# A change to a kernel

A Trainium2 kernel in raw Bass for eight cores. Each change is traced through the code before it is run; then its result is given, and at the end why.

## The inputs

From the reference program:

~~~python
D_MODEL = 1024
BATCH = 32
SEQ = 256
DEPTH = 1
DEC_BATCH = 4
DEC_SEQ = 2048
PAST_LEN = 256
GRID_W = 64
D_MIX = D_MODEL
M_HEADS = 4
M_HEAD_DIM = 128
M_WIDTH = M_HEADS * M_HEAD_DIM
M_CHUNK = 64
A_HEADS = 8
A_NOPE = 64
A_ROPE = 32
A_QK = A_NOPE + A_ROPE
A_VDIM = 64
A_WIDTH = A_HEADS * A_VDIM
Q_LORA = 384
KV_LORA = 256
ROPE_BASE = 10000.0
D_FF = 4 * D_MODEL
EPS = 1e-6
Q_BLOCK = 128
IN_SIZES = (M_WIDTH, M_WIDTH, M_WIDTH, M_WIDTH, 4 * M_HEADS, Q_LORA, KV_LORA, A_ROPE)
N_IN = 4 * M_WIDTH + 4 * M_HEADS + Q_LORA + KV_LORA + A_ROPE
def setup_inputs(seed: int = 0) -> dict:
    key = jax.random.key(seed)
    ks = jax.random.split(key, 32)
    f32 = jnp.float32
    def nrm(k, shape, s):
        return s * jax.random.normal(k, shape, f32)
    L = DEPTH
    i_bias = nrm(ks[20], (L, 2, 1, M_HEADS), 0.1)
    f_bias = jnp.linspace(3.0, 6.0, M_HEADS, dtype=f32) + nrm(ks[21], (L, 2, 1, M_HEADS), 0.1)
    return {
        "x_prompt": nrm(ks[0], (BATCH, SEQ, D_MODEL), 1.0),
        "x_sample": nrm(ks[1], (DEC_BATCH, DEC_SEQ, D_MODEL), 1.0),
        "cache_mla_ckv": nrm(ks[2], (DEC_BATCH, L, PAST_LEN, KV_LORA), 1.0),
        "cache_mla_krope": nrm(ks[3], (DEC_BATCH, L, PAST_LEN, A_ROPE), 1.0),
        "state_mlstm_C": nrm(ks[4], (DEC_BATCH, L, 2, M_HEADS, M_HEAD_DIM, M_HEAD_DIM), 0.05),
        "state_mlstm_n": nrm(ks[5], (DEC_BATCH, L, 2, M_HEADS, M_HEAD_DIM), 0.5),
        "state_mlstm_m": jax.random.uniform(ks[6], (DEC_BATCH, L, 2, M_HEADS), f32, -1.0, 2.0),
        "c": nrm(ks[7], (DEC_BATCH, D_MODEL), 1.0),
        "c_ctx": nrm(ks[8], (D_MODEL,), 1.0),
        "norm1_g": 1.0 + nrm(ks[9], (L, D_MODEL), 0.02),
        "norm2_g": 1.0 + nrm(ks[10], (L, D_MODEL), 0.02),
        "w_ada": nrm(ks[11], (L, D_MODEL, 6 * D_MODEL), 0.5 * D_MODEL ** -0.5),
        "b_ada": nrm(ks[12], (L, 6 * D_MODEL), 0.02),
        "w_in": nrm(ks[13], (L, D_MODEL, N_IN), D_MODEL ** -0.5),
        "mlstm_gate_b": jnp.concatenate([i_bias, f_bias], axis=2).reshape(L, 4 * M_HEADS),
        "mlstm_norm_g": 1.0 + nrm(ks[14], (L, M_WIDTH), 0.02),
        "q_lora_g": 1.0 + nrm(ks[15], (L, Q_LORA), 0.02),
        "kv_lora_g": 1.0 + nrm(ks[16], (L, KV_LORA), 0.02),
        "w_q_up": nrm(ks[17], (L, Q_LORA, A_HEADS * A_QK), Q_LORA ** -0.5),
        "w_kv_up": nrm(ks[18], (L, KV_LORA, A_HEADS * (A_NOPE + A_VDIM)), KV_LORA ** -0.5),
        "q_head_g": 1.0 + nrm(ks[19], (L, A_QK), 0.02),
        "k_head_g": 1.0 + nrm(ks[22], (L, A_QK), 0.02),
        "w_out": nrm(ks[23], (L, D_MIX, D_MODEL), D_MIX ** -0.5),
        "w_mlp_up": nrm(ks[24], (L, D_MODEL, D_FF), D_MODEL ** -0.5),
        "w_mlp_down": nrm(ks[25], (L, D_FF, D_MODEL), D_FF ** -0.5),
    }
~~~

## The kernel

This version passes the check below. Parts that the changes do not touch are left out, as marked.

~~~python
import numpy as np
from contextlib import ExitStack
import concourse.bass as bass
import concourse.mybir as mybir
from concourse.bass_utils import run_bass_kernel_spmd
F32 = mybir.dt.float32
BF16 = mybir.dt.bfloat16
AF = mybir.ActivationFunctionType
ALU = mybir.AluOpType
AX = mybir.AxisListType
EPS = 1e-6
NEG = -30000.0
# ... lines 13 to 19 left out
    def of(self, *name):
        return self.sem, self.at.get(name, 0)
# ... lines 22 to 26 left out
    def wait_ge(self, sem, value):
        if value > self.seen.get(id(sem), 0):
            self.eng.wait_ge(sem, value)
            self.seen[id(sem)] = value
class Ring:
    def __init__(self, tiles, where):
        self.tiles, self.where, self.k = tiles, where, 0
        self.freed = [None] * len(tiles)
    def take(self, name, sig, *event):
        i = self.k % len(self.tiles)
        self.k += 1
        before = self.freed[i]
        self.freed[i] = (sig, event)
        self.where[name] = self.tiles[i]
        return self.tiles[i], (before[0].of(*before[1]) if before else (None, 0))
# ... lines 42 to 45 left out
        ring.freed = self.freed[i:i + 1]
# ... lines 47 to 62 left out
def emit(nc, tables):
# ... lines 64 to 106 left out
    at_pe, at_act, at_dve, at_pool = signal("at_pe"), signal("at_act"), signal("at_dve"), signal("at_pool")
    ml_pe, ml_act, ml_dve, ml_pool = signal("ml_pe"), signal("ml_act"), signal("ml_dve"), signal("ml_pool")
# ... lines 109 to 160 left out
    def plan(sfx, isS):
        J = Box()
        J.s, J.isS = sfx, isS
        J.cond = 1 if isS else 0
        J.xin, J.yout = (xs, ys) if isS else (xp, yp)
        J.NT = 16 if isS else 8
        J.NK = 18 if isS else 8
# ... lines 168 to 172 left out
        J.hmaT = N("hmaT", [128, 8, 1024], BF16)
        keep = B.at
        J.qT = N("qT", [128, 4, 1024], BF16)
        J.ktok = N("ktok", [128, J.NT, 512], BF16)
        J.v1 = N("v1", [128, J.NT, 4, 130], BF16)
        J.motok = N("motok", [128, 8, 512], BF16)
        J.R = 96 if isS else 64
        J.G = N("G", [128, 2, J.R], F32)
        J.MX = N("MX", [128, 128], BF16)
        J.ML = N("ML", [128, 128], BF16)
        J.GX = N("GX", [128, 128], BF16)
        J.GL = N("GL", [128, 128], BF16)
        J.WX = N("WX", [128, 128], BF16)
        J.TS = N("TS", [128, 3, J.R], F32)
        J.mb = N("mb", [1, 104], F32)
        mix = B.at
        J.qlnT = N("qlnT", [128, 3, 1024], BF16)
        ckv_at = B.at
        J.ckvT = N("ckvT", [128, 2, J.NK * 128], BF16)
        J.kr = N("kr", [128, J.NK, 32], F32)
        lat = B.at
        if not isS:
            B.at = jobs[0].wu_at
        J.xt = two("xt", [128, 1024], F32)
        J.xnb = two("xnb", [128, 1024], BF16, 4)
        if not isS:
            assert lat <= jobs[0].wu_at and B.at <= jobs[0].wu_at + 16384
            B.at = jobs[0].wu_at + 16384
        J.ssb = ssb
        hT_at = B.at
        J.hTg = two("hTg", [128, 8, 512], BF16)
        J.mof = two("mof", [128, 512], F32)
        J.latf = two("latf", [128, 672], F32)
        J.lss = two("lss", [128, 2], F32)
        J.qlnb = two("qlnb", [128, 384], BF16)
        J.ckvf = two("ckvf", [128, 256], F32)
        J.ckvb = two("ckvb", [128, 256], BF16)
        if isS:
            J.ctxb = N("ctxb", [128, 2, 256], BF16)
        in_end = B.at
        J.wi = N("wi", [128, 8, 2736], BF16, True)
        assert B.at <= B.end - 8 * 2736 * 2
        if isS:
            B.at = hT_at
            J.wab = two("waba", [128, 8, 512], BF16, 4)
            assert B.at <= B.end - 8 * 2736 * 2
        B.at = lat
        J.KT = N("KT", [128, 8, J.NK * 128], BF16)
        if isS:
            J.QT = N("QT", [128, 8, 1024], BF16)
        J.V = N("V", [128, J.NK, 4, 192], BF16)
        if not isS:
            J.QT = N("QT", [128, 8, 1024], BF16)
            B.at = max(B.at, in_end)
        wgb_at = B.at
        J.Tq = N("Tq", [128, 8, 64], F32)
        J.sqk = two("sqk", [128, 8, 64], F32)
        J.qn = two("qn", [128, 8, 96], BF16)
        J.krb = N("krb", [128, J.NK, 32], BF16)
        J.onesr = N("onesr", [128, 128], F32)
        J.A = N("A", [128, 128], F32)
        J.gr = N("gr", [128, 128], F32)
        J.Mr = N("Mr", [128, 128], F32)
        J.Wr = N("Wr", [64, 128], F32)
        J.wr = N("wr", [128, 128], F32)
        J.flr = N("flr", [64, 128], F32)
        J.rem = two("rem", [64, 128], F32)
        J.mid = two("mid", [64, 128], BF16)
        J.lastc = N("lastc", [128, 2], F32)
        J.mcol = N("mcol", [128, 4], F32)
        J.dg = N("dg", [128, 128], F32)
        J.endrow = N("endrow", [1, 256], F32)
        J.mt = N("mt", [1, 32], F32)
        skr_at = B.at
        J.skr = N("skr", [128, J.NK], F32)
        J.ssk = N("ssk", [128, J.NK, 8], F32)
        J.ssq = two("ssq", [128, 8], F32)
        end = B.at
        B.at = base
        J.wq = N("wq", [128, 3, 768], BF16)
        J.wkv = N("wkv", [128, 2, 1024], BF16)
        J.sqq = N("sqq", [128, 8, 96], F32)
        J.cs = N("cs", [128, 16, 64], F32)
        assert B.at <= base + 16384
        B.at = junk_at
        J.rt = two("rt", [128, 8, 32], F32)
        B.at = ckv_at if isS else end
        J.Eb = two("Eb", [128, 1024], BF16, 3)
        J.rcpb = N("rcpb", [128, 1024], F32)
        if isS:
            B.at = wgb_at
            J.wgb = two("wabb", [128, 8, 512], BF16)
            assert B.at <= skr_at
        B.at = base
        J.ocp = N("ocp", [128, 1024], F32)
# ... lines 268 to 274 stand in the diff
        NCH = len(J.chains)
        J.Cst = two("Cst", [128, 4, 129], F32, 2)
        if not isS:
            at = B.at
            B.at = jobs[0].out_end
            J.Cst = J.Cst + [N("Cst%d" % ci, [128, 4, 129], F32) for ci in range(2, NCH)]
            assert B.at <= B.end - 16384
            B.at = at
        J.Cd = two("Cd", [128, 4, 129], F32, NCH)
        J.Cbs = two("Cbs", [128, 4, 129], BF16, NCH)
        J.kT = N("kT", [128, 4, 1024], BF16)
        J.hsum = N("hsum", [128, 8, 512], F32)
        J.Dm = two("Dm", [128, 512], F32)
        J.Pm = two("Pm", [128, 512], BF16)
        J.qs = two("qs", [128, 512], BF16)
        J.kw = two("kw", [128, 512], BF16)
        J.dn = two("dn", [128, 8], F32)
        J.mg = two("mg", [128, 512], F32)
        J.sqh = N("sqh", [128, 512], F32)
        J.hs = two("hs", [128, 4], F32)
        J.hmtok = two("hmtok", [128, 512], BF16)
        J.wo = N("wo", [128, 8, 1024], BF16, True)
        assert B.at <= B.end - 16384
        J.row_of = {}
        for d, s, tiles, full in J.chains:
            for i, tile in enumerate(tiles):
                if isS:
                    J.row_of[(d, tile)] = (32 + 4 * i) if not d else (4 * (i - 8) if full[i] else 64 + 4 * i)
                else:
                    J.row_of[(d, tile)] = 32 * (1 - d) + 16 * i + 4 * s
        J.blocks = [(0, True, 32), (32, False, 68), (64, True, 0)] if isS else [(0, True, 0), (32, False, 48)]
        J.units, at, done, place = [], {}, set(), [0] * NCH
        for u, ci in enumerate(turns):
            d, s, tiles, full = J.chains[ci]
            x = Box()
            x.u, x.ci, x.d, x.i = u, ci, d, place[ci]
            x.tile, x.full = tiles[x.i], full[x.i]
            x.row = J.row_of[(d, x.tile)]
            x.state = isS or x.i > 0
            x.feeds = x.i + 1 < len(tiles) and full[x.i + 1]
            x.next = J.row_of[(d, tiles[x.i + 1])] if x.i + 1 < len(tiles) else None
            x.prev = at.get(ci, -1)
            x.first = x.full and x.tile not in done
            x.last = x.full and x.tile in done
            if x.full:
                done.add(x.tile)
            at[ci] = u
            place[ci] += 1
            J.units.append(x)
        J.last_of = at
        J.fulls = [x.u for x in J.units if x.full]
        J.ends = [x.u for x in J.units if x.last]
        for x in J.units:
            x.f = J.fulls.index(x.u) if x.full else None
            x.e = J.ends.index(x.u) if x.last else None
        J.order = [J.units[u].tile for u in J.ends]
        B.at = keep
        J.xmid = N("xmid", [128, 8, 1024], F32)
        J.h2T = N("h2T", [128, 8, 1024], BF16)
        J.wu_at = B.at
        J.wu = two("wu", [128, 8, 1024], BF16)
        J.wd = two("wd", [128, 8, 1024], BF16)
        J.rl = two("rl", [128, 512], BF16)
        J.tmpy = two("tmpy", [128, 1024], F32)
        assert not isS or B.at <= B.end - 8 * 2736 * 2
        J.tmpx = two("tmpx", [128, 1024], F32)
        J.ssc = two("ssc", [128, 4], F32)
        J.xnc = two("xnc", [128, 1024], BF16, 4)
        J.out_end = B.at
        assert B.at <= B.end - 16384
        B.at = base
        J.ub = two("ub", [128, 8, 512], BF16)
        return J
    jobs.append(plan("S", True))
    jobs.append(plan("P", False))
    rope_v = rope_cs.rearrange("(j p) d -> p j d", p=128)
    wi_v = w_in.rearrange("(c p) n -> p c n", p=128)
    wa_v = w_ada.rearrange("(c p) n -> p c n", p=128)
    wu_v = w_up.rearrange("(c p) n -> p c n", p=128)
    wd_v = w_dn.rearrange("(f p) n -> p f n", p=128)
# ... lines 355 to 446 left out
    def by_act(J, h):
        return h == 7 if J.isS else h not in (1, 4)
# ... lines 449 to 453 left out
    def tensor_program(q):
        rings = [Ring(t, where) for t in ps_p]
        q.wait_ge(*ada_dve.of("scT", 1))
        for b in range(4):
            ps, freed = rings[2].take(("ada", b), ada_dve, "ada", b)
# ... lines 459 to 461 left out
        for ji, J in enumerate(jobs):
# ... lines 463 to 466 left out
    def tensor_in(q, J, big, trs, sml):
        pe, j = nc.tensor, J.s
        def turn(g, half):
            for k in (2 * half, 2 * half + 1):
                pt, freed = trs.take((j, "hT", g, k), in_dve, j, "hT", g, 2 * k + 1)
# ... lines 472 to 478 left out
        def query(g):
            hT = J.hTg[g % 2]
            for h in range(4):
                ps, freed = sml.take((j, "q", g, h), in_act, j, "q", g, h)
# ... lines 483 to 490 left out
        def keys_values(ti):
            hT, ts = tokens(ti)
            pb, freed = big.take((j, "kv", ti), in_act, j, "v", ti)
# ... lines 494 to 500 left out
        def output_gate(ti):
            hT, ts = tokens(ti)
            pb, freed = big.take((j, "mo", ti), in_act, j, "mo", ti)
# ... lines 504 to 508 left out
        def lowrank(ti):
            hT, ts = tokens(ti)
            pb, freed = big.take((j, "lat", ti), in_dve, j, "latf", ti)
# ... lines 512 to 531 left out
    def tensor_latent(q, J, trs, ti):
        pe, j = nc.tensor, J.s
        if is_own(ti):
            pt, freed = trs.take((j, "qln", ti), in_act, j, "qlnT", ti)
# ... lines 536 to 540 left out
        pt, freed = trs.take((j, "ckv", ti), in_act, j, "ckvT", ti)
        q.wait_ge(*freed)
        if ti < J.NT:
            q.wait_ge(*in_pool.of(j, "ckvb", ti))
            src = J.ckvb[ti % 2][:]
        else:
            q.wait_ge(*l_ctx.of(j))
            src = J.ctxb[:, ti - J.NT, :]
        for c in range(2):
            mm = pe.transpose(pt[:, c * 128:(c + 1) * 128], src[:, c * 128:(c + 1) * 128], identb[:])
        mm.then_inc(*in_pe(j, "ckv", ti))
    def tensor_attend(q, J, big, trs, sml):
# ... lines 553 to 557 left out
        for what, i in prep_order(J):
            if what == "latent":
                tensor_latent(q, J, trs, i)
            elif what == "kv":
                pb, freed = big.take((j, "akv", i), at_act, j, "v", i)
# ... lines 563 to 568 left out
            elif what == "kf":
                p, b = i
                k0, k1 = key_blocks(J)[b]
                q.wait_ge(*in_act.of(j, "ckvT", k1 // 128 - 1))
                ps, freed = sml.take((j, "kf", i), at_act if (p + b) % 2 else at_dve, j, "kf", i)
                q.wait_ge(*freed)
                for c in range(2):
                    mm = pe.matmul(ps[:, 0:k1 - k0], lhsT=J.wkv[:, c, p * 128:(p + 1) * 128], rhs=J.ckvT[:, c, k0:k1], start=c == 0, stop=c == 1)
                mm.then_inc(*at_pe(j, "kf", i))
            elif what == "q":
                pb, freed = big.take((j, "aq", i), at_dve, j, "r1", i)
                q.wait_ge(*freed)
                q.wait_ge(*in_act.of(j, "qlnT", i))
                for nb in range(2):
                    for c in range(3):
                        mm = pe.matmul(pb[:, nb * 512:nb * 512 + 384], lhsT=J.qlnT[:, c, i * 128:(i + 1) * 128], rhs=J.wq[:, c, nb * 384:(nb + 1) * 384], start=c == 0, stop=c == 2)
                mm.then_inc(*at_pe(j, "aq", i))
            elif what == "kr":
                t0, t1 = kr_blocks(J)[i]
                pt, freed = trs.take((j, "krT", i), at_act, j, "krT", i)
                q.wait_ge(*freed)
                q.wait_ge(*at_pool.of(j, "krb"))
                for t in range(t0, t1):
                    mm = pe.transpose(pt[0:32, (t - t0) * 128:(t - t0 + 1) * 128], J.krb[:, t, :], identb[:])
                mm.then_inc(*at_pe(j, "krT", i))
            elif what == "rows on TensorE":
                if i == 0:
                    q.wait_ge(*rows_free)
                tensor_rows(q, J, i)
            elif what == "qT":
                pt, freed = trs.take((j, "qT", i), at_act, j, "qT", i)
                q.wait_ge(*freed)
                q.wait_ge(*at_dve.of(j, "nope", i))
                q.wait_ge(*at_pool.of(j, "rope", i))
                for h in range(8):
                    mm = pe.transpose(pt[0:96, h * 128:(h + 1) * 128], J.qn[i % 2][:, h, :], identb[:])
                mm.then_inc(*at_pe(j, "qT", i))
        tensor_heads(q, J)
    def tensor_heads(q, J):
        pe, j = nc.tensor, J.s
        items = [(h, i) for h in range(8) for i in range(len(head_items(J)))]
        if J.isS:
            st, po, px = Ring(ps_h[0][0:2], where), Ring(ps_h[0][2:3], where), Ring(ps_h[2], where)
        else:
            st, po = Ring(ps_a[0][0:2], where), Ring(ps_a[0][2:4], where)
        def modulation(n):
            b, t = (n - MOD_FROM) // MOD_ITEMS, (n - MOD_FROM) % MOD_ITEMS
            if not 0 <= b < 8:
                return
            w = J.wgb[b % 2]
            if t == 0:
                q.wait_ge(*l_wab[b % 2].of(b))
            k, c = (t // 8, t % 8) if b in GATES else (0, t)
            if c == 0:
                _, freed = px.take(("ada2", b, k), ada_dve, "ada2", b, k)
                q.wait_ge(*freed)
            ps = where[("ada2", b, k)]
            if b in GATES:
                mm = pe.matmul(ps[:, :], lhsT=scT[:, c, k:k + 1].to_broadcast([128, 128]), rhs=w[:, c, :], start=c == 0, stop=c == 7)
            else:
                f = t // 4
                for c in (t % 4 * 2, t % 4 * 2 + 1):
                    mm = pe.matmul(ps[:, 2 * f:2 * f + 2], lhsT=w[:, c, f * 128:(f + 1) * 128], rhs=scT[:, c, :], start=c == 0, stop=c == 7)
            if t % 8 == 7 if b in GATES else t == 15:
                mm.then_inc(*ada_pe("ada2", b, k))
        def scores(n):
            h, i = items[n]
            ps, freed = st.take((j, "st", n), at_act, j, "E", n)
            q.wait_ge(*freed)
            for kt, q0, col, w in head_items(J)[i]:
                mm = pe.matmul(ps[:, col:col + w], lhsT=J.KT[0:96, h, kt * 128:(kt + 1) * 128], rhs=J.QT[0:96, h, q0:q0 + w], start=True, stop=True)
            mm.then_inc(*at_pe(j, "st", n))
        q.wait_ge(*l_rep.of(j))
        q.wait_ge(*at_act.of(j, "qT", 7))
        q.wait_ge(*at_act.of(j, "rk"))
        q.wait_ge(*at_pool.of(j, "one"))
        q.wait_ge(*ml_dve.of(j, "TS"))
        q.wait_ge(*at_dve.of(j, "kf", (3, len(key_blocks(J)) - 1)))
        q.wait_ge(*at_dve.of(j, "r1", 7))
        scores(0)
# ... lines 649 to 655 stand in the diff
            if n + 2 < len(items):
                scores(n + 2)
            E = J.Eb[n % 3]
            for kt, q0, col, w in head_items(J)[i]:
                fst = kt == 0 if J.isS else kt % 2 == 0
                lst = kt == 17 if J.isS else kt % 2 == 1
                if J.isS and i == 0:
                    q.wait_ge(*at_dve.of(j, "ocp", h - 1, q0))
                mm = pe.matmul(o[:, q0:q0 + w], lhsT=values(J, kt, h), rhs=E[:, col:col + w], start=fst, stop=lst)
            mm.then_inc(*at_pe(j, "pv", n))
            if J.isS:
                modulation(n)
    def tensor_rows(q, J, k):
        pe, j, R, ps = nc.tensor, J.s, J.R, ps_r
        if k == 0:
            q.wait_ge(*ml_act.of(j, "lf"))
            pe.transpose(ps[0:R, 0:128], J.G[:, 0, :], identf[:])
            pe.transpose(ps[0:R, 128:256], J.G[:, 1, :], identf[:]).then_inc(*ml_pe(j, "gates"))
        elif k == 1:
            q.wait_ge(*ml_dve.of(j, "lastc"))
            for i in range(2):
                mm = pe.transpose(ps[0:1, 256 + i * 128:256 + i * 128 + R], J.lastc[0:R, i:i + 1], identf[0:R, 0:R])
            mm.then_inc(*ml_pe(j, "ends"))
        elif k == 2:
            q.wait_ge(*ml_dve.of(j, "m"))
            for b0, back, m0 in J.blocks:
                mm = pe.matmul(ps[b0:b0 + 32, 0:1], lhsT=J.mb[0:1, m0:m0 + 32], rhs=J.onesr[0:1, 0:1], start=True, stop=True)
            mm.then_inc(*ml_pe(j, "m0"))
        elif k == 4:
            q.wait_ge(*ml_dve.of(j, "dg"))
            q.wait_ge(*ml_act.of(j, "fl"))
            pe.transpose(ps[:, 0:64], J.flr[0:64, :], identf[0:64, 0:64])
            pe.transpose(ps[:, 128:128 + R], J.wr[0:R, :], identf[0:R, 0:R])
            pe.matmul(ps[:, 256:256 + R], lhsT=J.onesr[0:R, :], rhs=J.dg[0:R, 0:R], start=True, stop=True).then_inc(*ml_pe(j, "TS"))
    def tensor_mlstm(q, J):
        pe, j = nc.tensor, J.s
        big, trs, sml = ps_m
        trs = Ring(trs, where)
        pD, pS, pW = sml
        pO, pU = (b[:, :].rearrange("p (b x) -> p b x", b=2) for b in big)
        q.wait_ge(*l_masks.of(1))
        q.wait_ge(*at_act.of(j, "E", 8 * len(head_items(J)) - 1))
        def ahead(x):
            if not x.full:
                return
            u, cols = x.u, slice(x.tile * 128, (x.tile + 1) * 128)
            before = J.fulls[x.f - 1] if x.f else -1
            q.wait_ge(*at_dve.of(j, "hma", 7 if J.isS else 6))
            if x.first:
                pt, freed = trs.take((j, "kT", x.tile), ml_act, j, "kT", x.tile)
                q.wait_ge(*freed)
                for h in range(4):
                    mm = pe.transpose(pt[:, h * 128:(h + 1) * 128], J.ktok[:, x.tile, h * 128:(h + 1) * 128], identb[:])
                mm.then_inc(*ml_pe(j, "kT", x.tile))
            q.wait_ge(*ml_dve.of(j, "TS"))
            q.wait_ge(*ml_act.of(j, "D", before))
            heads = slice(x.row, x.row + 4)
            pe.matmul(pD[:, :], lhsT=J.GX[:, :], rhs=selb[:, heads].unsqueeze(2).to_broadcast([128, 4, 128]), start=True, stop=False)
            pe.matmul(pD[:, :], lhsT=J.GL[:, :], rhs=selb[:, heads].unsqueeze(2).to_broadcast([128, 4, 128]), start=False, stop=False)
            pe.matmul(pD[:, :], lhsT=identb[:], rhs=maskb[:, x.d, :].unsqueeze(1).to_broadcast([128, 4, 128]), start=False, stop=False)
            for h in range(4):
                one = selb[:, x.row + h:x.row + h + 1]
                pe.matmul(pD[:, h * 128:(h + 1) * 128], lhsT=one.to_broadcast([128, 128]), rhs=J.MX[:, :], start=False, stop=False)
                mm = pe.matmul(pD[:, h * 128:(h + 1) * 128], lhsT=one.to_broadcast([128, 128]), rhs=J.ML[:, :], start=False, stop=h == 3)
            mm.then_inc(*ml_pe(j, "D", u))
            q.wait_ge(*ml_dve.of(j, "Pm", before))
            q.wait_ge(*at_dve.of(j, "hma", 7))
            if J.isS:
                q.wait_ge(*ada_dve.of("ada2", 7, 1))
            q.wait_ge(*ml_act.of(j, "kT", x.tile))
            for h in range(4):
                mm = pe.matmul(pS[:, h * 128:(h + 1) * 128], lhsT=J.kT[:, h, cols], rhs=J.qT[:, h, cols], start=True, stop=True)
            mm.then_inc(*ml_pe(j, "S", u))
            if x.state:
                q.wait_ge(*ml_dve.of(j, "qs", before))
                for h in range(4):
                    mm = pe.matmul(pW[:, h * 128:(h + 1) * 128], lhsT=selb[:, x.row + h:x.row + h + 1].to_broadcast([128, 128]), rhs=J.WX[:, :], start=True, stop=True)
                mm.then_inc(*ml_pe(j, "W", u))
        def main(x):
            u = x.u
            if x.full:
# ... lines 737 to 749 left out
            q.wait_ge(*(ml_pool if x.full else ml_dve).of(j, "kw", u))
# ... lines 751 to 753 left out
        def ending(x):
            pt, freed = trs.take((j, "hm", x.tile), ml_act, j, "hmT", x.tile)
# ... lines 756 to 760 left out
        n = len(J.units)
# ... lines 762 to 765 left out
        for s in range(-1, n + 3):
            if 0 <= s + 1 < n:
                ahead(J.units[s + 1])
            if 0 <= s < n:
                main(J.units[s])
            if 0 <= s - 3 < n and J.units[s - 3].last:
                ending(J.units[s - 3])
# ... lines 773 to 775 left out
    def tensor_project(q, J, big, k):
        pe, j, ti = nc.tensor, J.s, J.order[k]
        pb, freed = big.take((j, "out", k), oo_dve, j, "tmpx", k)
# ... lines 779 to 785 left out
    def tensor_out(q, J, big, trs, sml):
        pe, j = nc.tensor, J.s
        def turn(g):
            for k in range(4):
                pt, freed = trs.take((j, "h2", g, k), oo_dve, j, "h2", g, 2 * k + 1)
# ... lines 791 to 797 left out
        def up(qq, g):
            q.wait_ge(*l_wu[qq % 2].of(j, qq))
            for fb in range(8):
                ps, freed = sml.take((j, "up", qq, g, fb), up_act, j, "rl", qq, g, fb)
# ... lines 802 to 806 left out
        def down(qq, g):
            q.wait_ge(*l_wd[qq % 2].of(j, qq))
            for tt in range(4):
                ti = g * 4 + tt
                pb, freed = big.take((j, "dn", qq, ti), up_dve, j, "tmpy", qq, ti)
# ... lines 812 to 836 left out
        for ji, J in enumerate(jobs):
# ... lines 838 to 913 left out
    def scalar_attend(q, J):
        act, j = nc.scalar, J.s
        q.wait_ge(*ada_dve.of("ghn"))
        for what, i in prep_order(J):
            if what == "latent":
                scalar_latent(q, J, i)
            elif what == "kv":
                pb = where[(j, "akv", i)]
                q.wait_ge(*at_pe.of(j, "akv", i))
                q.wait_ge(*at_dve.of(j, "ssk", i - 2))
# ... lines 924 to 933 left out
            elif what == "q":
                q.wait_ge(*at_pe.of(j, "aq", i))
                q.wait_ge(*at_dve.of(j, "ssq", i - 1))
                act.activation(out=J.sqq[:].rearrange("p (t h) d -> p t (h d)", t=2), in_=where[(j, "aq", i)][:, :].rearrange("p (t x) -> p t x", t=2)[:, :, 0:384], func=AF.Square).then_inc(*at_act(j, "sqq", i))
                ss = J.ssq[i % 2]
                q.wait_ge(*at_dve.of(j, "ssq", i))
# ... lines 940 to 956 left out
        q.wait_ge(*at_dve.of(j, "ss"))
# ... lines 958 to 961 left out
    def scalar_heads(q, J):
        act, j = nc.scalar, J.s
        NI = len(head_items(J))
        q.wait_ge(*at_act.of(j, "rk"))
        def inverse(h):
            o, s = halves(h)
            q.wait_ge(*at_pe.of(j, "pv", h * NI + NI - 1))
            q.wait_ge(*at_dve.of(j, "hma", h - 2))
# ... lines 970 to 972 left out
        for h in range(8):
            for i in range(NI):
                n = h * NI + i
# ... lines 976 to 979 left out
                else:
                    for kt, q0, col, w in head_items(J)[i]:
                        e = act.activation(out=J.Eb[n % 3][:, col:col + w], in_=where[(j, "st", n)][:, col:col + w], func=AF.Exp, scale=J.ssk[:, kt, h:h + 1])
                    e.then_inc(*at_act(j, "E", n))
            if h and by_act(J, h - 1):
# ... lines 985 to 1004 left out
    def scalar_mlstm(q, J):
# ... lines 1006 to 1010 left out
        def ahead(x):
            if not x.full:
                return
            if x.first:
                q.wait_ge(*ml_pe.of(j, "kT", x.tile))
                q.wait_ge(*at_dve.of(j, "hma", 7))
# ... lines 1017 to 1025 left out
        def squared(x):
            q.wait_ge(*ml_dve.of(j, "h", x.u))
            q.wait_ge(*ml_dve.of(j, "hred", J.units[J.ends[x.e - 1]].tile if x.e else -1))
# ... lines 1029 to 1038 left out
        n = len(J.units)
        for s in range(-1, n + 3):
            if 0 <= s + 1 < n:
                ahead(J.units[s + 1])
            if 0 <= s - 2 < n and J.units[s - 2].last:
                normed(J.units[s - 2])
            if 0 <= s - 1 < n:
                main(J.units[s - 1])
            if 0 <= s - 1 < n and J.units[s - 1].last:
                squared(J.units[s - 1])
            if 0 <= s - 3 < n and J.units[s - 3].last:
                ending(J.units[s - 3])
# ... lines 1051 to 1069 left out
    def featured(q, ps, kind, half, event):
        dve, f = nc.vector, slice(4 * half, 4 * half + 4)
        src = ps[:, 0:8].rearrange("p (k r) -> p r k", r=2)
        bias = badaT[:, kind, f].unsqueeze(1).to_broadcast([128, 2, 4])
        out = ab[:, :, kind ^ 1, f]
        if kind % 2 == 0:
            dve.tensor_tensor(out=out, in0=src, in1=bias, op=ALU.add).then_inc(*ada_dve(*event))
        else:
            gain = ngT[:, kind // 2, f].unsqueeze(1).to_broadcast([128, 2, 4])
            dve.scalar_tensor_tensor(out=out, in0=src, scalar=1.0, in1=bias, op0=ALU.add, op1=ALU.add).then_inc(*ada_dve("sum", kind, half))
# ... lines 1080 to 1090 left out
        for ji, J in enumerate(jobs):
# ... lines 1092 to 1131 left out
            q.wait_ge(*in_pool.of(j, "ckvb", ti - 2))
            dve.scalar_tensor_tensor(out=J.ckvf[k2][:], in0=lf[:, 384:640], scalar=ls[:, 1:2], in1=gkvbc[:], op0=ALU.mult, op1=ALU.mult).then_inc(*in_dve(j, "ckvf", ti))
        first = J.isS
        for what, i in in_order(J):
            if what == "norm" and (J.isS or i >= 4):
                vector_norm(q, J, i)
            elif what == "turn":
                if first:
                    q.wait_ge(*l_adac.of(1))
                    for b in range(4):
                        q.wait_ge(*ada_pe.of("blk", b))
                        featured(q, where[("ada", b)], b // 2, b % 2, ("ada", b))
                    q.wait_ge(*ada_dve.of("ada", 3))
                    first = False
                turn(*i)
            elif what == "lat":
                if i == 0:
                    if not J.isS:
                        q.wait_ge(*o_y[1].of("S", 7))
                    dve.memset(J.v1[:, :, :, 128:129], 1.0).then_inc(*in_dve(j, "v1"))
                lowrank(i)
        if J.isS:
            dve.tensor_scalar(out=ghr[:, 64:128], in0=ghr[:, 64:128], scalar1=float(96 ** -0.5), scalar2=None, op0=ALU.mult).then_inc(*ada_dve("gqh"))
            dve.scalar_tensor_tensor(out=ghn[:, 2:3], in0=ghn[:, 0:1], scalar=float(96 ** -0.5), in1=ghn[:, 1:2], op0=ALU.mult, op1=ALU.mult).then_inc(*ada_dve("ghn"))
    def swapped(ap):
        return ap.rearrange("p n (s d) -> p n s d", s=2)[:, :, ::-1, :]
    def split(ap):
        return ap.rearrange("p n (s d) -> p n s d", s=2)
    def vector_attend(q, J):
        dve, j = nc.vector, J.s
        gq = ghr[:, 64:96].unsqueeze(1)
        q.wait_ge(*ada_dve.of("ghn"))
        for what, i in prep_order(J):
            if what == "kv":
                q.wait_ge(*at_act.of(j, "sqk", i))
                dve.tensor_reduce(out=J.ssk[:, i, :], in_=J.sqk[i % 2][:], axis=AX.X, op=ALU.add).then_inc(*at_dve(j, "ssk", i))
            elif what == "kf":
                p, b = i
                if not (p + b) % 2:
                    k0, k1 = key_blocks(J)[b]
                    q.wait_ge(*at_pe.of(j, "kf", i))
                    for e in range(2):
                        r = slice(e * 64, e * 64 + 64)
                        dve.tensor_scalar(out=J.KT[0:64, 2 * p + e, k0:k1], in0=where[(j, "kf", i)][r, 0:k1 - k0], scalar1=ghn[r, 2:3], scalar2=None, op0=ALU.mult).then_inc(*at_dve(j, "kf", i))
            elif what == "q":
                pb = where[(j, "aq", i)][:, :].rearrange("p (t x) -> p t x", t=2)[:, :, 0:384].rearrange("p t (h d) -> p t h d", h=4)
                qn, ss = J.qn[i % 2][:].rearrange("p (t h) d -> p t h d", t=2), J.ssq[i % 2]
                q.wait_ge(*at_act.of(j, "sqq", i))
                q.wait_ge(*at_pool.of(j, "rope", i - 2))
                dve.tensor_reduce(out=ss[:], in_=J.sqq[:], axis=AX.X, op=ALU.add).then_inc(*at_dve(j, "ssq", i))
                r0, r1 = (r[:].rearrange("p (t h) d -> p t h d", t=2) for r in J.rt)
                q.wait_ge(*at_pool.of(j, "rsum", i - 1))
                if J.isS:
                    q.wait_ge(*at_pool.of(j, "Tq"))
                    for t in range(2):
                        rows = slice(4 * t, 4 * t + 4)
                        c0 = J.Tq[:, i, 0:32].unsqueeze(1).to_broadcast([128, 4, 32])
                        c1 = J.Tq[:, i, 32:64].unsqueeze(1).to_broadcast([128, 4, 32])
                        dve.tensor_tensor(out=J.rt[0][:, rows, :], in0=pb[:, t, :, 64:96], in1=c0, op=ALU.mult).then_inc(*at_dve(j, "r0", i))
                        dve.tensor_tensor(out=split(J.rt[1][:, rows, :]), in0=swapped(pb[:, t, :, 64:96]), in1=split(c1), op=ALU.mult).then_inc(*at_dve(j, "r", i))
                else:
                    g4 = gq.unsqueeze(1).to_broadcast([128, 2, 4, 32])
                    dve.tensor_tensor(out=r0, in0=pb[:, :, :, 64:96], in1=g4, op=ALU.mult).then_inc(*at_dve(j, "r", i))
                q.wait_ge(*at_act.of(j, "rq", i))
                q.wait_ge(*at_pe.of(j, "qT", i - 2))
                rs = ss[:].rearrange("p (t h) -> p t h", t=2).unsqueeze(3).to_broadcast([128, 2, 4, 64])
                dve.tensor_tensor(out=qn[:, :, :, 0:64], in0=pb[:, :, :, 0:64], in1=rs, op=ALU.mult).then_inc(*at_dve(j, "nope", i))
                at_dve.at[(j, "r1", i)] = at_dve.n
            elif what == "rows":
                vector_rows(q, J, i)
        q.wait_ge(*at_pool.of(j, "kr2"))
        dve.tensor_reduce(out=J.skr[:], in_=kr_squares(J), axis=AX.X, op=ALU.add).then_inc(*at_dve(j, "skr"))
        q.wait_ge(*at_dve.of(j, "skr"))
        dve.tensor_tensor(out=J.ssk[:], in0=J.ssk[:], in1=J.skr[:].unsqueeze(2).to_broadcast([128, J.NK, 8]), op=ALU.add).then_inc(*at_dve(j, "ss"))
        vector_factors(q, J)
        NI = len(head_items(J))
        def head(h):
            o, s = halves(h)
            po, src = where[(j, "o", h)], where[(j, "o", h)]
            if by_act(J, h):
# ... lines 1212 to 1223 stand in the diff
            dve.tensor_tensor(out=J.hmaT[o, 4 + h // 2, :], in0=src[o, :], in1=J.rcpb[o, :], op=ALU.mult).then_inc(*at_dve(j, "hma", h))
        def modulation(b, k):
            ps = where[("ada2", b, k)]
            q.wait_ge(*ada_pe.of("ada2", b, k))
            if b in GATES:
                dst = (g1bc if b < 4 else g2bc)[:, k, (b % 2) * 512:(b % 2 + 1) * 512]
                q.wait_ge(*l_gb.of(3))
                dve.tensor_tensor(out=dst, in0=ps[:, :], in1=dst, op=ALU.add).then_inc(*ada_dve("ada2", b, k))
            else:
                featured(q, ps, 2 + (b - 2) // 2, b % 2, ("ada2", b, 0))
        def early(u):
            q.wait_ge(*at_pe.of(j, "st", 8 * NI - 1))
            vector_weighted(q, J, J.units[u])
        work = [(NI * h + NI, head, (h,)) for h in range(8)]
        if J.isS:
            work += [(MOD_FROM + MOD_ITEMS * b + (8 * k + 8 if b in GATES else 16), modulation, (b, k)) for b in range(8) for k in range(2 if b in GATES else 1)]
            work += [(8 * NI - 1, early, (u,)) for u in range(2)]
        for _, step, of in sorted(work, key=lambda x: x[0]):
            step(*of)
    def vector_rows(q, J, k):
        dve, j, R, ps = nc.vector, J.s, J.R, ps_r
        def turned(ap, back):
            return ap[:, ::-1] if back else ap
        if k == 0:
            dve.memset(J.onesr[:], 1.0).then_inc(*ml_dve(j, "onesr"))
            dve.memset(J.ML[64:128, :], 0.0).then_inc(*ml_dve(j, "ML0"))
            dve.memset(J.GL[64:128, :], 0.0).then_inc(*ml_dve(j, "GL0"))
            if not J.isS:
                dve.memset(J.mb[:], 0.0).then_inc(*ml_dve(j, "mb"))
        elif k == 1:
            q.wait_ge(*ml_pe.of(j, "gates"))
            q.wait_ge(*ml_dve.of(j, "onesr"))
            for b0, back, _ in J.blocks:
                b = slice(b0, b0 + 32)
                dve.tensor_tensor_scan(out=turned(J.A[b, :], back), data0=J.onesr[b, :], data1=turned(ps[b, 128:256], back), initial=0.0, op0=ALU.mult, op1=ALU.add).then_inc(*ml_dve(j, "A"))
            q.wait_ge(*ml_dve.of(j, "A"))
            dve.tensor_tensor(out=J.gr[0:R, :], in0=ps[0:R, 0:128], in1=J.A[0:R, :], op=ALU.add).then_inc(*ml_dve(j, "g"))
            q.wait_ge(*ml_dve.of(j, "g"))
            for b0, back, _ in J.blocks:
                b = slice(b0, b0 + 32)
                dve.tensor_tensor_scan(out=turned(J.Mr[b, :], back), data0=turned(J.gr[b, :], back), data1=turned(J.gr[b, :], back), initial=LOW, op0=ALU.max, op1=ALU.max).then_inc(*ml_dve(j, "P"))
            q.wait_ge(*ml_dve.of(j, "P"))
            for b0, back, _ in J.blocks:
                b, e = slice(b0, b0 + 32), 0 if back else 127
                dve.tensor_copy(out=J.lastc[b, 0:1], in_=J.A[b, e:e + 1]).then_inc(*ml_dve(j, "lastA"))
                dve.tensor_copy(out=J.lastc[b, 1:2], in_=J.Mr[b, e:e + 1]).then_inc(*ml_dve(j, "lastc"))
        elif k == 2:
            q.wait_ge(*ml_pe.of(j, "ends"))
            dve.tensor_copy(out=J.endrow[:].rearrange("o (k x) -> o k x", k=2)[:, :, 0:R], in_=ps[0:1, 256:512].rearrange("o (k x) -> o k x", k=2)[:, :, 0:R]).then_inc(*ml_dve(j, "endrow"))
            q.wait_ge(*ml_dve.of(j, "endrow"))
            if J.isS:
                q.wait_ge(*l_m.of(1))
                for part, (m0, r0) in enumerate(((0, 64), (68, 32), (32, 0))):
                    for h in range(4):
                        if part == 2:
                            q.wait_ge(*ml_dve.of(j, "m1", h))
                        one = dve.tensor_tensor_scan(out=J.mb[0:1, m0 + 4 + h:m0 + 36:4], data0=J.endrow[0:1, 128 + r0 + h:128 + r0 + 32:4], data1=J.endrow[0:1, r0 + h:r0 + 32:4], initial=J.mb[0:1, m0 + h:m0 + h + 1], op0=ALU.max, op1=ALU.subtract)
                        one.then_inc(*ml_dve(j, "m1" if part == 0 else "m", *((h,) if part == 0 else ())))
            else:
                mb = J.mb[0:1, 0:96].rearrange("o (d x) -> o d x", d=2)
                A, P = (J.endrow[0:1, i * 128:i * 128 + 64].rearrange("o (d x) -> o d x", d=2) for i in range(2))
                mt = J.mt[0:1, :].rearrange("o (d x) -> o d x", d=2)
                for i in range(2):
                    q.wait_ge(*ml_dve.of(j, "mb" if i == 0 else "m1"))
                    dve.tensor_tensor(out=mt, in0=P[:, :, 16 * i:16 * i + 16], in1=mb[:, :, 16 * i:16 * i + 16], op=ALU.max).then_inc(*ml_dve(j, "mt", i))
                    q.wait_ge(*ml_dve.of(j, "mt", i))
                    dve.tensor_tensor(out=mb[:, :, 16 * i + 16:16 * i + 32], in0=mt, in1=A[:, :, 16 * i:16 * i + 16], op=ALU.subtract).then_inc(*ml_dve(j, "m" if i else "m1"))
        elif k == 3:
            q.wait_ge(*ml_pe.of(j, "m0"))
            dve.tensor_copy(out=J.mcol[0:R, 0:1], in_=ps[0:R, 0:1]).then_inc(*ml_dve(j, "m0"))
            q.wait_ge(*ml_dve.of(j, "m0"))
            dve.tensor_scalar(out=J.mcol[0:R, 1:2], in0=J.lastc[0:R, 1:2], scalar1=J.mcol[0:R, 0:1], scalar2=-1.0, op0=ALU.max, op1=ALU.mult).then_inc(*ml_dve(j, "nM"))
            dve.tensor_scalar(out=J.Mr[0:64, :], in0=J.Mr[0:64, :], scalar1=J.mcol[0:64, 0:1], scalar2=None, op0=ALU.max).then_inc(*ml_dve(j, "M"))
            q.wait_ge(*ml_act.of(j, "dec"))
            dve.tensor_scalar(out=J.dg[0:R, 0:R], in0=identf[0:R, 0:R], scalar1=J.mcol[0:R, 2:3], scalar2=None, op0=ALU.mult).then_inc(*ml_dve(j, "dg"))
        else:
            q.wait_ge(*ml_pool.of(j, "W1"))
            dve.tensor_tensor(out=J.WX[64:128, :], in0=J.Wr[:], in1=J.WX[0:64, :], op=ALU.subtract).then_inc(*ml_dve(j, "W2"))
    def vector_factors(q, J):
        dve, j, src = nc.vector, J.s, ps_r[:, 0:384].rearrange("p (k x) -> p k x", k=3)
        q.wait_ge(*ml_pe.of(j, "TS"))
        dve.tensor_copy(out=J.TS[:, 0, 0:64], in_=src[:, 0, 0:64]).then_inc(*ml_dve(j, "TSf"))
        dve.tensor_copy(out=J.TS[:, 1:3, :], in_=src[:, 1:3, 0:J.R]).then_inc(*ml_dve(j, "TS"))
    def vector_weighted(q, J, x):
        dve, j = nc.vector, J.s
        q.wait_ge(*ml_pe.of(j, "U", x.u - 2))
        dve.tensor_tensor(out=J.kw[x.u % 2][:].rearrange("p (h c) -> p h c", h=4), in0=J.ktok[:, x.tile, :].rearrange("p (h c) -> p h c", h=4), in1=J.TS[:, 1, x.row:x.row + 4].unsqueeze(2).to_broadcast([128, 4, 128]), op=ALU.mult).then_inc(*ml_dve(j, "kw", x.u))
    def vector_mlstm(q, J):
        dve, j = nc.vector, J.s
        pS, pW = ps_m[2][1], ps_m[2][2]
        pO, pU = (b[:, :].rearrange("p (b x) -> p b x", b=2)[:, :, 0:258] for b in ps_m[0])
        O4 = pO.rearrange("p b (h c) -> p b h c", c=129)
        q.wait_ge(*ml_dve.of(j, "TS"))
        q.wait_ge(*at_pe.of(j, "pv", 8 * len(head_items(J)) - 1))
        def four(ap):
            return ap.rearrange("p (h c) -> p h c", h=4)
        def ahead(x):
            u, cols = x.u, slice(x.tile * 128, (x.tile + 1) * 128)
            if not x.full:
                if u >= 2:
# ... lines 1324 to 1334 left out
        def main(x):
            u = x.u
            if x.full:
# ... lines 1338 to 1364 left out
        def normed(x):
# ... lines 1366 to 1368 left out
            if x.e >= 2:
                q.wait_ge(*ml_pe.of(j, "hm", J.units[J.ends[x.e - 2]].tile))
            dve.tensor_tensor(out=four(J.hmtok[k][:]), in0=four(J.mg[k][:]), in1=J.hs[k][:].unsqueeze(2).to_broadcast([128, 4, 128]), op=ALU.mult).then_inc(*ml_dve(j, "hm", x.tile))
        n = len(J.units)
        for s in range(-1, n + 3):
            if 0 <= s + 1 < n:
                ahead(J.units[s + 1])
            if 0 <= s < n:
                main(J.units[s])
            if 0 <= s - 2 < n and J.units[s - 2].last:
                normed(J.units[s - 2])
            if 0 <= s - 1 < n and J.units[s - 1].last:
                squared(J.units[s - 1])
# ... lines 1382 to 1435 left out
        S = jobs[0]
# ... lines 1437 to 1441 left out
        for ji, J in enumerate(jobs):
# ... lines 1443 to 1491 left out
    def gpsimd_attend(q, J):
# ... lines 1493 to 1515 left out
        def rope(i):
            r0, r1 = J.rt
            q.wait_ge(*at_dve.of(j, "r", i))
# ... lines 1519 to 1534 left out
        if J.isS:
# ... lines 1536 to 1538 left out
            q.wait_ge(*at_dve.of(j, "ss"))
# ... lines 1540 to 1543 left out
    def gpsimd_mlstm(q, J):
# ... lines 1545 to 1551 left out
        def weighted(x):
            if not x.full:
# ... lines 1554 to 1556 left out
        behind = {x.prev: x for x in J.units if x.prev >= 0}
        weighted(J.units[0])
        if J.isS:
            for x in J.units:
# ... lines 1561 to 1563 left out
        for x in J.units:
            if x.u + 1 < len(J.units):
                weighted(J.units[x.u + 1])
# ... lines 1567 to 1569 left out
            if x.last:
                k = x.e % 2
                q.wait_ge(*ml_dve.of(j, "h", x.u))
                if x.e >= 2:
                    q.wait_ge(*ml_dve.of(j, "hm", J.units[J.ends[x.e - 2]].tile))
                pool.tensor_tensor(out=J.mg[k][:], in0=J.hsum[:, x.tile, :], in1=J.motok[:, x.tile, :], op=ALU.mult).then_inc(*ml_pool(j, "mg", x.tile))
    def gpsimd_out(q, J):
        pool, j = nc.gpsimd, J.s
        q.wait_ge(*ml_dve.of(j, "C", len(J.units) - 1))
        q.wait_ge(*ml_pe.of(j, "U", len(J.units) - 1))
# ... lines 1580 to 1612 left out
        for ji, J in enumerate(jobs):
# ... lines 1614 to 1681 left out
    def sync_out(q, J):
        q.wait_ge(*ml_pe.of(J.s, "U", len(J.units) - 1))
# ... lines 1684 to 1699 left out
    for J in jobs:
        J.up_before = up_before
# ... lines 1702 to 1749 left out
    for core in range(8):
# ... lines 1751 to 1789 left out
    for core in range(8):
# ... lines 1791 to 1810 left out
~~~

## The check

Each version is built for the chip and then run in the instruction-level simulator with its race detector on. The run must end, and the outputs must be finite and agree with the reference within bounds. A version can fail by a data race, a semaphore race, a deadlock, NaN or inf, wrong values, a read of memory that it has not written, or a refusal by the build. The simulator fills memory that was never written with NaN and refuses most reads of bytes that still belong to an earlier tile. The race detector takes semaphore waits and drains, with what follows from them, as order. Queue order serves between TensorE's matmuls and transposes, except in the row-tile case below; on another engine it does not order a compute instruction's write after an earlier compute instruction's read, whatever the distance. It also counts as data races, when nothing orders them, two engines on one PSUM bank and 32-partition quadrant, reads included; two matmuls from different row tiles of one tiling mode into one bank and quadrant; and two Pool instructions in which different Q7 cores both read or both write the same 16 partitions, the cores being counted from each operand's start partition. A wait on an engine's compute instruction covers its earlier compute instructions. Most reads of SBUF or PSUM bytes last written under another tensor's name are refused, padding included.

## Change 1, to the kernel above

~~~diff
--- before.py
+++ after.py
@@ -268,7 +268,7 @@
         B.at = mix
         if isS:
             J.chains = [(0, 0, list(range(8)), [True] * 8), (1, 0, list(range(15, -1, -1)), [False] * 8 + [True] * 8)]
-            turns = [1, 1, 1, 1, 0] * 2 + [1, 0] * 6 + [1] * 2
+            turns = [1, 0] * 8 + [1] * 8
         else:
             J.chains = [(d, s, [2 * s + d, 2 * s + 1 - d], [True] * 2) for s in range(4) for d in range(2)]
             turns = list(range(8)) * 2
@@ -649,7 +649,8 @@
         scores(1)
         for n, (h, i) in enumerate(items):
             if i == 0:
-                o, freed = po.take((j, "o", h), at_dve, j, "hma", h)
+                gone = ("hma", h) if by_act(J, h) else ("ocp", h, 512)
+                o, freed = po.take((j, "o", h), at_dve, j, *gone)
                 if not J.isS:
                     q.wait_ge(*freed)
             q.wait_ge(*at_act.of(j, "E", n))
@@ -1212,12 +1213,11 @@
                 q.wait_ge(*at_act.of(j, "rcp", h))
             else:
                 q.wait_ge(*at_pe.of(j, "pv", h * NI + NI - 1))
-                if J.isS:
-                    src = J.ocp
-                    q.wait_ge(*at_dve.of(j, "hma", h - 1))
-                    for q0 in (0, 512):
-                        dve.tensor_copy(out=J.ocp[:, q0:q0 + 512], in_=po[:, q0:q0 + 512]).then_inc(*at_dve(j, "ocp", h, q0))
-                    q.wait_ge(*at_dve.of(j, "ocp", h, 512))
+                src = J.ocp
+                q.wait_ge(*at_dve.of(j, "hma", h - 1))
+                for q0 in (0, 512):
+                    dve.tensor_copy(out=J.ocp[:, q0:q0 + 512], in_=po[:, q0:q0 + 512]).then_inc(*at_dve(j, "ocp", h, q0))
+                q.wait_ge(*at_dve.of(j, "ocp", h, 512))
                 q.wait_ge(*at_dve.of(j, "hma", h - 2))
                 dve.reciprocal(out=J.rcpb[o, :], in_=src[s, :]).then_inc(*at_dve(j, "rcp", h))
                 q.wait_ge(*at_dve.of(j, "rcp", h))
~~~

### Trace

1. The diff in order.
   - Hunk 1: the S `turns` list, which sets which chain owns each of the 24 units. Through `x.u` it sets the slots `J.kw[u % 2]`, the waits `("U", u - 2)`, `fulls`, `ends` and `J.order`.
   - Hunk 2: the event under which a `po` PSUM tile is handed back, now `("ocp", h, 512)` for heads where `by_act` is false.
   - Hunk 3: the `J.ocp` copy, with its waits, now also runs for job P (h 1 and 4).

2. Hunk 1, counts. The old list has 8 + 6 + 2 = 16 ones and 2 + 6 = 8 zeros. The new list has 8 + 8 = 16 ones and 8 zeros. `place` therefore never runs past chain 1 (16 tiles) or chain 0 (8 tiles).
   - Old: units 0 to 3 are chain 1, tiles 15 to 12, not full. Unit 4 is chain 0, tile 0, the first full unit.
   - New: unit 0 is chain 1 tile 15, not full; unit 1 is chain 0 tile 0, full; unit 2 is tile 14, not full; unit 14 is tile 8, not full; unit 15 is chain 0 tile 7, full; units 16 to 23 are tiles 7 to 0, full and last.
   - `ends` is 16 to 23 in both versions. `J.order` goes from 4,5,3,6,2,7,1,0 to 7,6,...,0.

3. Hunk 1, `hsum` and `kT`. Is any tile ended before it was begun? All chain 0 units are `first` (u = 1, 3, ..., 15), and all `last` units come at 16 or later. Tile 7 begins at 15 and ends at 16, next to each other. The old list had tile 4 at 15 and 16, so that spacing is nothing new. `trs` takes `kT` at s = 14 at the latest and `hm` from s = 19, so the ring events keep their order. This closes.

4. Hunk 1, the chain state. Does a nonfull unit beside a full one break the chain? `x.prev` and `x.next` are per chain: unit 14 (tile 8) has `feeds` true and its successor is unit 16; unit 1 has prev -1. Full beside nonfull also stood at units 4/5 and 8/9. The updates of `Cst`, `Cd` and `Cbs` are in left-out lines, and nothing printed speaks against them.

5. Hunk 1, who writes `J.kw`. The consumer chooses the producer by kind: `q.wait_ge(*(ml_pool if x.full else ml_dve).of(j, "kw", u))`. On Pool, `weighted` begins `if not x.full:`, so full units are Pool's. On VectorE, `ahead` has `if not x.full:` then `if u >= 2:`, because units 0 and 1 come from `work += [(8 * NI - 1, early, (u,)) for u in range(2)]`.
   - `early(u)` calls `vector_weighted(q, J, J.units[u])` without testing `full`.
   - Old: units 0 and 1 were both nonfull, so VectorE alone wrote `kw[0]` and `kw[1]`.
   - New: `early(1)` takes unit 1, which is full. VectorE writes `J.kw[1]` from `ktok` tile 0 and `TS` row 32, and Pool's `weighted(J.units[1])`, called in the first trip of its loop (`x.u + 1` = 1), writes the same `J.kw[1]`.

6. Are the two writes of `kw[1]` ordered?
   - VectorE side: `early(1)` waits `at_pe` `("st", 8 * NI - 1)` and `ml_pe` `("U", -1)`. The latter is an absent name, so `of` gives 0 and there is no wait. Nothing in it waits for Pool.
   - Pool side: a wait on `U` of u - 2 would also be `U` of -1, again none. The old first full unit, 4, could wait `U` of 2, which followed the early writes. Before `weighted(J.units[1])` only the start of `gpsimd_mlstm`, `weighted(J.units[0])` (nothing, as unit 0 is not full) and the S loop stand; their waits are left out.
   - Sort position: early has key 8·NI - 1 and head 7 has key 8·NI, so early runs before `hma` 7. A Pool wait on `hma` 7 would order them. A wait on `TS` or on TensorE's last `pv` would not.

7. Does the layout force Pool to wait for `hma` 7? In S, bytes from `mix`: `Cst` to 4160, `Cd` to 8320, `Cbs` to 10432, `kT` to 18624, `hsum` to 35008, `Dm` to 39104, `Pm` to 41152, `qs` to 43200, `kw` to 45248.
   - `KT` begins at 6144 + 9216 + 2304 = 17664 and ends at 54528. So `kw` lies in `KT`, free after the last `st`, which is why `early` waits only for that.
   - `Eb` is 6144 to 12288 and `rcpb` 12288 to 16384. `Cd` and `Cbs` overlap only `Eb`, free after the last `pv`. Only `kT`, written by ScalarE, overlaps `rcpb`, and its printed wait is `hma` 7.
   - So for its printed S output Pool needs no wait on `hma` 7. Does the last `pv` imply `early(1)`? At i == 0 of head 7, TensorE waits `ocp` of head 6, which VectorE issues before early; later items wait `E` from ScalarE. No printed edge runs from early to `pv`. Two engines then write the same bytes with no printed order. Both compute the same product, so the values would be right; it is the overlap itself that counts.

8. Hunk 2, job P. `po` has two tiles: h = 1 in tile 1, h = 3 in tile 1, h = 4 in tile 0, h = 6 in tile 0. Does anything read `po` after `("ocp", 1, 512)`? With `src = J.ocp`, `reciprocal` and the last product read SBUF, so the copies are the last readers. Head 3's wait on `ocp` 1 closes the PSUM bank question. In S `freed` is not waited on, and the per-half `ocp` wait of h - 1 (at most 6, none by ScalarE) is unchanged.

9. Hunk 3, job P. `ocp` stands at `base`, 4096 bytes, over `wq` (4608 bytes). Are the `wq` reads done? VectorE waits `at_pe` `pv` of head 1 first; the `aq` matmuls precede that on TensorE and a wait covers earlier instructions. `hma` h - 1 covers the earlier `ocp` reader. All 1024 columns and 128 partitions are written before the read, after a wait on `("ocp", h, 512)`. The product takes `J.ocp[o, :]` and `J.rcpb[o, :]`, same start quadrant, so the two-input quadrant hazard that the Trainium skill's VectorE page describes does not arise. The copy is PSUM to SBUF in fp32, legal on VectorE.

10. Deadlock? P's head 3 waits VectorE's head 1, which waits `hma` 0 and `pv` of head 1; no cycle. VectorE's `early(1)` depends only on finished scores.

11. Weighing. Hunks 2 and 3 close. Hunk 1 leaves `early` over `range(2)` while unit 1 now belongs to Pool, so `J.kw[1]` gains a second writer with no printed order. What would save it is a wait in the left-out start of `gpsimd_mlstm` that covers late VectorE work, which the S layout does not ask for. The forecast is a data race on `kw[1]` between VectorE and Pool, with a pass as the alternative.

Verdict before the run: it fails with a data race (chance of passing: 30 in 100).

### Result

The version failed with a data race.

~~~text
RaceCondition: Single-core race (core 0)
WRITE(kw1_S_163) without proper synchronization with prior op WRITE(kw1_S_163) which is DVE instruction #301, but this WRITE is only synchronized with DVE instructions through #297.
Prior Instruction I-10182 : DVE TensorTensor out=[dt.bfloat16@kw1_S_163_set:[[512, 128], [1, 512]]] in=[dt.bfloat16@ktok_S_66_set:[[8192, 128], [1, 512]], dt.float32@TS_S_75_set+128:[[288, 128], [1, 4], [0, 128]]] op=AluOpType.mult  update:S[ml_dve]++1
Current Instruction I-11865 :  PL TensorTensor out=[dt.bfloat16@kw1_S_163_set:[[512, 128], [1, 512]]] in=[dt.bfloat16@ktok_S_66_set:[[8192, 128], [1, 512]], dt.float32@TS_S_75_set+128:[[288, 128], [1, 4], [0, 128]]] op=AluOpType.mult  update:S[ml_pool]++1
~~~

## Trying a fix

Steps 5 to 7 found it: DVE #301, I-10182, is `early(1)`; Pool's I-11865 is `weighted(J.units[1])`, ordered after DVE only through #297. Unit 1 is now full, hence Pool's. `early` must skip full units; ordering both writes would keep a useless duplicate.

~~~diff
--- before.py
+++ after.py
@@ -1238,5 +1238,5 @@
         if J.isS:
             work += [(MOD_FROM + MOD_ITEMS * b + (8 * k + 8 if b in GATES else 16), modulation, (b, k)) for b in range(8) for k in range(2 if b in GATES else 1)]
-            work += [(8 * NI - 1, early, (u,)) for u in range(2)]
+            work += [(8 * NI - 1, early, (u,)) for u in range(2) if not J.units[u].full]
         for _, step, of in sorted(work, key=lambda x: x[0]):
             step(*of)
~~~

Unit 0 stays with `early`, unit 1 is left to Pool alone, and TensorE already waits for Pool's `kw` there; from unit 2 on, `ahead` serves the nonfull units. The new risk is that Pool's first write to `kw[1]`, over `KT`, relies on left-out waits at its start; job P, whose unit 0 is full, likely needs the same. Left-out state updates may also assume the old turns. Neither outweighs the direct cure. Chance of passing: 80 in 100.

The patched version passed the check.

The pass confirms that a single writer for unit 1 clears the race, and the check found no second fault behind it; the patched version was not run on a chip. The patch cures the fault. It gives up VectorE's early write of unit 1, while unit 0 keeps its own. Hunks 2 and 3 passed only together with hunk 1. The forecast's remarks on Pool's start, job P and the state updates are guesses at left-out lines.

## Why change 1 failed

The rule is the check's: two engines write the same bytes and nothing orders the two writes. Before the change units 0 and 1 were chain 1 tiles, not full, so VectorE alone wrote them.

The code suggests that only the checker objects. Both engines write the same product, and TensorE's `ahead` waits `at_dve` `hma` 7, which follows `early(1)`, before unit 1's matmuls read `kw`. That assumes both engines round alike, which is not run.

The trace in hindsight. Steps 5 to 7 decided it, and their finding holds.

Step 7 has a false detail. "`Cd` and `Cbs` overlap only `Eb`": `Cd` spans 4160 to 8320 while `Eb` starts at 6144, so it also covers part of `qlnT` (0 to 6144), and both overlap `ckvT` (6144 to 15360), `Cbs` (8320 to 10432) lying wholly inside it. The finding does not depend on it.

The other counts recompute, among them 16 ones and 8 zeros, `kw` ending at 45248, and `ends` 16 to 23.

Steps 6 and 7 rested on the left-out start of `gpsimd_mlstm` and on Pool's S loop. The failing run settles that doubt: no wait there covered `early(1)`. Step 4 rested on left-out state updates; the patched version keeps the new `turns` and passed, so the check found no fault in them.

To carry over. When a schedule list is reordered, check every call that takes units by fixed index, such as `for u in range(2)`, against the property (`full`) that decides which engine produces that unit.
